# A change to a kernel

A Trainium2 kernel in raw Bass. Each change is traced through the code before it is run; then its result is given, and at the end why.

## The inputs

From the reference program:

~~~python
D_MODEL = 1024
BATCH = 1
SEQ = 512
DEPTH = 1
ATTN_HEAD_DIM = 64
ATTN_WIDTH = D_MODEL // 2
ATTN_HEADS = ATTN_WIDTH // ATTN_HEAD_DIM
GLA_HEADS = 4
GLA_VAL_WIDTH = D_MODEL // 2
GLA_KEY_WIDTH = GLA_VAL_WIDTH // 2
GLA_DK = GLA_KEY_WIDTH // GLA_HEADS
GLA_DV = GLA_VAL_WIDTH // GLA_HEADS
GLA_GATE_RANK = 16
GLA_TAU = 16.0
GLA_CHUNK = 64
MIX_WIDTH = ATTN_WIDTH + GLA_VAL_WIDTH
IN_SPLITS = (ATTN_WIDTH, ATTN_WIDTH, ATTN_WIDTH,
             GLA_KEY_WIDTH, GLA_KEY_WIDTH, GLA_VAL_WIDTH, GLA_VAL_WIDTH, 2 * GLA_GATE_RANK)
IN_WIDTH = sum(IN_SPLITS)
DILATED_BRANCHES = ((128, 1), (512, 4), (2048, 16))
HALF_SPAN = 64
T5_BUCKETS = 32
T5_MAX_DISTANCE = 1024
NEG_INF = -1e30
N_EXPERTS = 32
TOP_K = 4
D_FF = D_MODEL
SWIGLU_LIMIT = 7.0
SWIGLU_ALPHA = 1.702
MOE_BLOCK = 128
NORM_EPS = 1e-5
kernel_name = "hybrid_dilated_attn_gla_moe_encoder"
_drawn_inputs = setup_inputs
def setup_inputs(seed: int = 0) -> dict:
    key = jax.random.key(seed)
    ks = jax.random.split(key, 20)
    f32 = jnp.float32
    nrm = lambda k, shape, s: jax.random.normal(k, shape, f32) * s
    return {
        "x": nrm(ks[0], (BATCH, SEQ, D_MODEL), 1.0),
        "norm1_g": 1.0 + nrm(ks[1], (DEPTH, D_MODEL), 0.02),
        "w_in": nrm(ks[2], (DEPTH, D_MODEL, IN_WIDTH), D_MODEL ** -0.5),
        "rel_bias": nrm(ks[3], (T5_BUCKETS, ATTN_HEADS), 0.5),
        "gla_wg_fwd": nrm(ks[4], (DEPTH, GLA_GATE_RANK, GLA_KEY_WIDTH), GLA_GATE_RANK ** -0.5),
        "gla_bg_fwd": nrm(ks[5], (DEPTH, GLA_KEY_WIDTH), 0.1),
        "gla_wg_bwd": nrm(ks[6], (DEPTH, GLA_GATE_RANK, GLA_KEY_WIDTH), GLA_GATE_RANK ** -0.5),
        "gla_bg_bwd": nrm(ks[7], (DEPTH, GLA_KEY_WIDTH), 0.1),
        "gla_norm_g": 1.0 + nrm(ks[8], (DEPTH, GLA_VAL_WIDTH), 0.02),
        "w_out": nrm(ks[9], (DEPTH, MIX_WIDTH, D_MODEL), MIX_WIDTH ** -0.5),
        "norm2_g": 1.0 + nrm(ks[10], (DEPTH, D_MODEL), 0.02),
        "router_w": nrm(ks[11], (DEPTH, D_MODEL, N_EXPERTS), D_MODEL ** -0.5),
        "router_b": nrm(ks[12], (DEPTH, N_EXPERTS), 0.01),
        "moe_w1": nrm(ks[13], (DEPTH, N_EXPERTS, D_MODEL, 2 * D_FF), D_MODEL ** -0.5),
        "moe_b1": nrm(ks[14], (DEPTH, N_EXPERTS, 2 * D_FF), 0.01),
        "moe_w2": nrm(ks[15], (DEPTH, N_EXPERTS, D_FF, D_MODEL), D_FF ** -0.5),
        "moe_b2": nrm(ks[16], (DEPTH, N_EXPERTS, D_MODEL), 0.01),
        "final_g": 1.0 + nrm(ks[17], (D_MODEL,), 0.02),
    }
def setup_inputs(seed=0):
    import zlib
    import numpy as np
    out = dict(_drawn_inputs(seed))
    spreads = {}
    factors = {'moe_b1': 8.0, 'moe_b2': 8.0, 'final_g': 2.874}
    for name, (base, spread) in spreads.items():
        noise = np.random.default_rng([zlib.crc32(name.encode()), seed]).standard_normal(out[name].shape)
        drawn = base * np.exp(spread * noise) if base else spread * noise
        out[name] = __import__('jax').numpy.asarray(drawn.astype(out[name].dtype))
    for name, factor in factors.items():
        out[name] = (out[name] * factor).astype(out[name].dtype)
    return out
~~~

## The kernel

This version passes the check below. Parts that the changes do not touch are left out, as marked.

~~~python
from contextlib import ExitStack
import numpy as np
import concourse.bass as bass
from concourse import mybir
F32 = mybir.dt.float32
I32 = mybir.dt.int32
U32 = mybir.dt.uint32
ALU = mybir.AluOpType
ACT = mybir.ActivationFunctionType
AX = mybir.AxisListType
P = 128
D, SEQ = 1024, 512
NT, NK = SEQ // P, D // P
HA, DH = 8, 64
NP = HA // 2
HG, DK, DV = 4, 64, 128
CH = 64
NCH = SEQ // CH
RANK, TAU = 16, 16.0
IN_W = 3104
OFF_AQ, OFF_AK, OFF_AV, OFF_GQK, OFF_GV, OFF_GO, OFF_GZ = 0, 512, 1024, 1536, 2048, 2560, 3072
EPS = 1e-5
E, TOPK, FF = 32, 4, 1024
NF = FF // P
LIMIT, ALPHA = 7.0, 1.702
SLOTS = 96
MAXB = E + SEQ * TOPK // SLOTS
COLS = MAXB + 2
GR = 32
NG = SLOTS // GR
NJ = P // GR
THR = (SEQ - 1) // SLOTS
PAD = 4096
NEG = -1e30
REL = 1024
TW = SEQ + 3 * P
CI, CU, CO, CIO, CTH = 0, 128, 256, 384, 480
NCF = CTH + THR
CSEL = 0
CTK = CSEL + NG * P
CJ = CTK + NT * TOPK
NCL = CJ + 1
V1, V2, VB, VG, NV = 0, 8, 16, 20, 24
# ... lines 44 to 62 left out
    nb, exact = 16, 8
# ... lines 64 to 71 left out
ATTENTION_ORDER = (("s", 2), ("pt", 0), ("gT", 0), ("pt", 1), ("pv", 0), ("s", 3), ("pt", 2), ("pv", 1),
# ... lines 73 to 107 left out
def encoder_block(nc, x, norm1_g, norm2_g, bg_f, bg_b, gla_g, w_in, rel_bias, wg_f, wg_b, w_out, router_w, router_b,
                  w1, b1, w2, b2, final_g, const_f, const_late, const_i, const_rel, out):
    ctx = ExitStack()
    def sem(name):
        return ctx.enter_context(nc.semaphore(name))
    ARENA = 24832
    FIXED = 28376
    arena = ctx.enter_context(nc.sbuf_tensor("arena", [P, ARENA], F32))
    fixed = ctx.enter_context(nc.sbuf_tensor("fixed", [P, FIXED], F32))
    def view(buf, at, *shape, parts=P, dt=F32):
        n = int(np.prod(shape))
        a = buf[0:parts, at:at + n]
        if dt is not F32:
            a = a.bitcast(dt)
        if len(shape) == 2:
            a = a.rearrange("p (a b) -> p a b", a=shape[0])
        if len(shape) == 3:
            a = a.rearrange("p (a b c) -> p a b c", a=shape[0], b=shape[1])
        if len(shape) == 4:
            a = a.rearrange("p (a b c d) -> p a b c d", a=shape[0], b=shape[1], c=shape[2])
        return a
    R = [4096 * i for i in range(7)]
# ... lines 130 to 135 left out
    KD, KS = view(arena, R[2], 4, 512), view(arena, R[2] + 2048, 4, 512)
    ST = view(arena, R[0], 4, NCH, DV)
    KN = view(arena, R[1], 4, NT, P)
    AB = view(arena, R[3], 4, 512)
    OS = view(arena, R[3] + 2048, NT, 512)
    WO = view(arena, R[4], NK, D)
    W1 = view(arena, 0, NK, 2 * FF)
    W2 = view(arena, R[4], NF, D)
    at = 0
    def take(n):
        nonlocal at
        at += n
        return at - n
    o_x, o_nt, o_qk, o_av = take(4096), take(4096), take(4096), take(2048)
    o_gqk, o_gv, o_go, o_zt = take(2048), take(2048), take(2048), take(512)
    o_t, o_a = take(4 * TW), take(2048)
    X = view(fixed, o_x, NT, D)
    NTt = view(fixed, o_nt, NK, SEQ)
    MIX = view(fixed, o_nt, NK, SEQ)
    XN = view(fixed, o_qk, NT, D)
    QK = view(fixed, o_qk, NK, SEQ)
    AV = view(fixed, o_av, NT, 512)
    SG = view(fixed, o_av, NT, 512)
    GQ, GK = view(fixed, o_gqk, 2, SEQ), view(fixed, o_gqk + 1024, 2, SEQ)
    GV, GO = view(fixed, o_gv, NT, 512), view(fixed, o_go, NT, 512)
    ZT = view(fixed, o_zt, SEQ, parts=32)
    LP = [view(buf, o, NT, SEQ) for buf, o in (
        (fixed, o_gqk), (fixed, o_nt), (arena, R[4]), (arena, R[4] + 2048),
        (fixed, o_gv), (fixed, o_go), (fixed, o_gqk), (fixed, o_a))]
    PT = [view(arena, R[1] + 2048 * i, NT, SEQ) for i in range(4)]
    RELF = view(fixed, o_go, REL, parts=HA)
    OH = view(fixed, o_gv, REL, parts=33)
    TB = view(fixed, o_t, 4, TW)
    MSQ = view(fixed, o_a, 3, 512)
    HN = view(fixed, o_qk, NT, D)
    HT = view(fixed, o_gqk, 2, NK, P)
    OHT = view(fixed, o_gqk + 3584, NT, TOPK, E)
    OHV = view(fixed, o_nt + 512, NT, TOPK, E)
    MSEL = view(fixed, o_gqk + 4096, NT, E)
    RK = view(fixed, o_nt + 1152, NT, E)
    LG = view(fixed, o_gqk + 4224, NT, E)
    MX = view(fixed, o_gqk + 4352, NT, 8)
    IX = view(fixed, o_gqk + 4384, NT, 8, dt=U32)
    IXF = view(fixed, o_gqk + 4416, NT, 8)
    GT = view(fixed, o_nt + 1504, NT, TOPK)
    RA, SA, OV, CA = (view(fixed, o_nt + 1520 + 16 * i, NT * TOPK) for i in range(4))
    OVC = view(fixed, o_nt + 1584, NT * TOPK, THR)
    CMP = view(fixed, o_nt + 1664, E, THR)
    NB = view(fixed, o_nt + 1824, E)
    BE = view(fixed, o_nt + 1856, E)
    BS = view(fixed, o_nt + 1888, E)
    EF = view(fixed, o_nt + 1920, MAXB, parts=1)
    g4 = view(fixed, o_nt + 1984, NT, 1)
    EC = view(fixed, o_nt + 2048, MAXB, E, parts=1)
    GM = view(fixed, o_nt + 3800, NT, E)
    ONS = view(fixed, o_gqk + 2048, NT * TOPK, SLOTS)
    ONC = view(fixed, o_av, 2, NT * TOPK, COLS)
    T96 = view(fixed, o_av + 1760, 2, COLS, parts=SLOTS)
    XG = view(fixed, o_qk, D, parts=SLOTS)
    XT = view(fixed, o_qk + 1024, NK, SLOTS)
    HB = view(fixed, o_nt, NG, 2 * FF // NJ)
    SGM = view(fixed, o_nt + 1536, NG, FF // NJ)
    ACTV = view(fixed, o_nt + 2304, NG, FF // NJ)
    ATT = view(fixed, o_gqk, NG, 2, NJ, GR)
    YN = view(fixed, o_gqk + 768, NG, D // NJ)
    o_l = o_t + 2304
    CL = view(fixed, o_l, NCL)
    SID = view(fixed, o_l + NCL, NG, COLS, dt=I32)
    GAT = view(fixed, o_l + NCL + NG * COLS, NG, COLS)
    TOK = view(fixed, o_l + NCL + 2 * NG * COLS, COLS, parts=SLOTS, dt=I32)
    B1T = view(fixed, o_t, 2 * FF // NJ)
    B1Q = view(fixed, o_t + 512, 2 * FF // NJ)
    FG = view(fixed, o_a, D)
    CF = view(fixed, take(NCF), NCF)
    CIt = view(fixed, take(2 * P), 2 * P, dt=I32)
    VT = view(fixed, take(NV), NV)
    GI = view(fixed, take(1), 1, parts=SLOTS, dt=I32)
    SI = view(fixed, take(NG), NG, dt=I32)
    GTC = view(fixed, take(NG), NG)
    GMT = view(fixed, o_a + 1024, SEQ, parts=E)
    B2R = view(fixed, o_t + 1024, D, parts=E)
    EG = view(fixed, take(32), 4, NCH)
    st4 = view(fixed, take(NT), NT)
# ... lines 219 to 222 left out
    EMAP = view(fixed, take(64), 64, parts=1, dt=I32)
    RB = view(fixed, take(E), E)
    held = view(fixed, take(3 + NG), 3 + NG)
    RWs = view(fixed, o_t + 2048, NK, E)
    assert at <= FIXED, at
    VRW = view(fixed, o_zt, P, parts=NV)
    RX = view(fixed, o_zt + 128, HA, parts=33)
    WGt = view(fixed, o_t + 3 * FF, 2, 256, parts=32)
    JUNK = view(fixed, o_a, D)
    ident = CF[:, CI:CI + P]
    ones = CF[:, CO:CO + P]
    above = CF[:, CU:CU + P]
    bank = [ctx.enter_context(nc.psum_tensor(f"bank{i}", [P, 512], F32)) for i in range(8)]
    rel_d = nc.dram_tensor("rel_d", [HA, REL], F32)
    hn_d = nc.dram_tensor("hn_d", [SEQ, D], F32)
    sum_d = nc.dram_tensor("sum_d", [SEQ * NJ, D // NJ], F32)
    jobs = pre_jobs()
    index = {name: j for j, (name, _) in enumerate(jobs)}
# ... lines 241 to 247 left out
    def bank_of(name):
        return bank[index[name] % 8]
    def wait_empty(eng, *names):
        most = {}
        for n in names:
            j = index[n]
            most[jobs[j][1]] = max(most.get(jobs[j][1], 0), emptied[j])
        for e, v in most.items():
            eng.wait_ge(bank_empty[e], v)
    def wait_full(eng, name):
        eng.wait_ge(bank_full, index[name] + 1)
# ... lines 259 to 262 left out
    s_relst, s_wo, s_rw = sem("rel_stored"), sem("wout_loaded"), sem("router_loaded")
# ... lines 264 to 266 left out
    s_sq, s_sd, s_xn = sem("squares_summed"), sem("root_taken"), sem("x_normalized")
# ... lines 268 to 277 left out
    s_rw2 = sem("router_scaled")
    s_exg, s_exr = sem("top_logits_ready"), sem("top_exp_ready")
    s_tabr = sem("table_ready")
    s_acc0 = sem("residual_stored")
    s_emap = sem("expert_map_ready")
    s_w1 = [sem(f"w1_slot{k}_loaded") for k in range(NK)]
    s_w2 = [sem(f"w2_slot{k}_loaded") for k in range(NF // 2)]
    s_used = sem("weight_slot_used")
    s_idx, s_gath, s_yst = sem("indices_copied"), sem("tokens_gathered"), sem("y_added")
    s_xtp, s_xt = sem("x_transposed"), sem("xt_ready")
    s_b1 = sem("b1_loaded")
    s_b1p, s_b1z = sem("b1_spread"), sem("b1_buffer_zero")
    s_hf, s_sig, s_act = sem("hidden_full"), sem("sigmoid_ready"), sem("act_ready")
    s_gi, s_gc = sem("glu_input_ready"), sem("gates_copied")
    s_atp, s_at = sem("act_transposed"), sem("act_t_ready")
    s_yf, s_yn = sem("y_full"), sem("y_ready")
# ... lines 294 to 296 left out
    PE_PER_BLOCK = NK + NF // 2
    LATE = 3
    STEPS = 9
# ... lines 300 to 302 left out
    def _(sp):
# ... lines 304 to 315 left out
        def first_w1(slots):
            for k in slots:
                sp.dma_start(W1[:, k, :], w1[0, k * P:(k + 1) * P, :]).then_inc(s_w1[k], 16)
# ... lines 319 to 324 left out
        sp.wait_ge(s_b1z, 1)
        sp.dma_start(B1Q[::GR, :], b1[0, :].rearrange("(j n) -> j n", j=NJ)).then_inc(s_b1, 16)
        sp.dma_start(B2R, b2).then_inc(s_b2, 16)
        wait_full(sp, ("wo", NT - 1, 1))
        for f in range(NF // 2):
            sp.dma_start(W2[:, 2 * f:2 * f + 2, :],
                         w2[0, 2 * f * P:(2 * f + 2) * P, :].rearrange("(a p) n -> p a n", p=P)).then_inc(s_w2[f], 16)
        sp.wait_ge(s_emap, 1)
        blocks = sp.value_load(EMAP[0:1, MAXB:MAXB + 1], min_val=E, max_val=MAXB)
        with sp.Fori(1, blocks) as g:
            e = sp.value_load(EMAP[0:1, bass.ds(g, 1)], min_val=0, max_val=E - 1)
            sp.wait_ge(s_b1p, g)
            sp.dma_start(B1Q[::GR, :], b1[bass.ds(e, 1), :].rearrange("e (j n) -> (e j) n", j=NJ)).then_inc(s_b1, 16)
            for k in range(NK):
                sp.wait_ge(s_used, PE_PER_BLOCK * g - PE_PER_BLOCK + k + 1)
                sp.dma_start(W1[:, k, :],
                             w1[bass.ds(e, 1), k * P:(k + 1) * P, :].rearrange("e p n -> (e p) n")
                             ).then_inc(s_w1[k], 16)
            for f in range(NF // 2):
                sp.wait_ge(s_used, PE_PER_BLOCK * g - PE_PER_BLOCK + NK + f + 1)
                sp.dma_start(W2[:, 2 * f:2 * f + 2, :],
                             w2[bass.ds(e, 1), 2 * f * P:(2 * f + 2) * P, :].rearrange("e (a p) n -> p (e a) n", p=P)
                             ).then_inc(s_w2[f], 16)
        nb = sp.value_load(EMAP[0:1, MAXB:MAXB + 1], min_val=E, max_val=MAXB)
        sp.wait_ge(s_b1p, nb)
        sp.dma_start(B1Q[::GR, :], b1[0, :].rearrange("(j n) -> j n", j=NJ)).then_inc(s_b1, 16)
        sp.wait_ge(s_yst, 48 * nb)
        rows = sum_d.ap().rearrange("(t p j) n -> t p (j n)", p=P, j=NJ)
        for t in range(NT):
            sp.dma_start(X[:, t, :], rows[t]).then_inc(s_yl[t], 16)
        for t in range(NT):
            sp.wait_ge(s_fin, t + 1)
# ... lines 357 to 359 left out
    def _(pe):
        done = [0]
        def begin(name):
            j = index[name]
            assert j == done[0], (name, jobs[done[0]])
            done[0] += 1
            if j >= 8:
                pe.wait_ge(bank_empty[jobs[j - 8][1]], emptied[j - 8])
            return bank[j % 8]
        def full(ins):
            ins.then_inc(bank_full, 1)
# ... lines 371 to 387 left out
        def features(name, w, c):
            b = begin(name)
            for k in range(NK):
                m = pe.matmul(b[:, :], w[:, k, c * P:(c + 1) * P], NTt[:, k, :], start=k == 0, stop=k == NK - 1)
            full(m)
        def tokens(name, w, t):
            b = begin(name)
            for k in range(NK):
                m = pe.matmul(b[:, :], NTt[:, k, t * P:(t + 1) * P], w[:, k, :], start=k == 0, stop=k == NK - 1)
            full(m)
# ... lines 398 to 421 left out
        def attention_scores(i):
            for t in range(NT):
                for hh in range(2):
                    r = slice(DH * hh, DH * hh + DH)
                    b = begin(("s", 2 * i + hh, t))
                    full(pe.matmul(b[:, :], QK[r, i, t * P:(t + 1) * P], QK[r, NP + i, :], start=True, stop=True))
# ... lines 428 to 449 left out
        def scores(t):
            for par in range(2):
                b = begin(("at", t, par))
                r = slice(DK * par, DK * par + DK)
                for fc in range(2):
                    for d in range(2):
                        i = 2 * d + fc
                        n = 2 * fc + d
                        m = pe.matmul(b[:, n * P:(n + 1) * P], KD[r, i, t * P:(t + 1) * P],
                                      QD[r, i, t * P:(t + 1) * P], start=True, stop=True)
                full(m)
# ... lines 461 to 516 left out
        for t in range(NT + 2):
# ... lines 518 to 524 left out
            if t >= 2:
                u = t - 2
                pe.wait_ge(s_rw2, 1)
# ... lines 528 to 532 left out
            if 1 <= t <= NT:
                u = t - 1
                pe.wait_ge(s_xn, NT + u + 1)
                for q in range(2):
                    b = begin(("hT", u, q))
# ... lines 538 to 562 left out
        full(m)
        wait_empty(pe, ("tab",))
        b = begin(("rep",))
        for g in range(NG):
# ... lines 567 to 570 left out
        def x_transposes(n):
            pe.wait_ge(s_gath, n)
            for q in range(2):
                for c in range(4):
                    k = 4 * q + c
                    m = pe.transpose(bank[6 + q][:, c * SLOTS:(c + 1) * SLOTS], XG[:, k * P:(k + 1) * P],
                                     ident[0:SLOTS, 0:SLOTS])
                m.then_inc(s_xtp, 1)
        def hidden(r, k):
            for j in range(NJ):
                m = pe.matmul(bank[r][GR * j:GR * (j + 1), :], XT[:, k, GR * r:GR * (r + 1)],
                              W1[:, k, 512 * j:512 * (j + 1)], start=k == 0, stop=k == NK - 1)
            return m
        def product(r, f2):
            for c in range(2):
                for j in range(NJ):
                    m = pe.matmul(bank[3 + r // 2][GR * j:GR * (j + 1), 256 * (r % 2):256 * (r % 2 + 1)],
                                  ATT[:, r, c, f2, :], W2[:, 2 * f2 + c, 256 * j:256 * (j + 1)],
                                  start=f2 == 0 and c == 0 and r != 1, stop=f2 == NF // 2 - 1 and c == 1,
                                  skip_group_check=True)
            return m
        wait_empty(pe, ("rep",), ("gmT",))
        x_transposes(16)
        blocks = pe.value_load(EMAP[0:1, MAXB:MAXB + 1], min_val=E, max_val=MAXB)
        with pe.Fori(0, blocks) as g:
            pe.wait_ge(s_xt, 2 * g + 2)
            for k in range(NK - LATE):
                pe.wait_ge(s_w1[k], 16 * g + 16)
                for r in range(NG):
                    m = hidden(r, k)
                m.then_inc(s_used, 1)
            for k in range(NK - LATE, NK):
                pe.wait_ge(s_w1[k], 16 * g + 16)
            for r in range(NG):
                for k in range(NK - LATE, NK):
                    m = hidden(r, k)
                    if r == NG - 1:
                        m.then_inc(s_used, 1)
                if r < NG - 1:
                    m.then_inc(s_hf, 1)
            def act_transposes(r):
                pe.wait_ge(s_act, NG * g + r + 1)
                for c in range(2):
                    m = pe.transpose(bank[r][:, c * P:(c + 1) * P], ACTV[:, r, c * P:(c + 1) * P], ident)
                m.then_inc(s_atp, 1)
            act_transposes(0)
            x_transposes(16 * g + 32)
            pe.wait_ge(s_at, NG * g + 1)
            for f2 in range(2):
                pe.wait_ge(s_w2[f2], 16 * g + 16)
                product(0, f2)
            act_transposes(1)
            pe.wait_ge(s_w2[2], 16 * g + 16)
            product(0, 2)
            pe.wait_ge(s_at, NG * g + 2)
            for f2 in range(3):
                product(1, f2)
            pe.wait_ge(s_w2[3], 16 * g + 16)
            product(0, 3)
            act_transposes(2)
            product(1, 3).then_inc(s_yf, 1)
            pe.wait_ge(s_at, NG * g + 3)
            for f2 in range(4):
                product(2, f2).then_inc(s_used, 1)
        nb = pe.value_load(EMAP[0:1, MAXB:MAXB + 1], min_val=E, max_val=MAXB)
        pe.wait_ge(s_yn, NG * nb)
        pe.wait_ge(s_xt, 2 * nb + 2)
        pe.wait_ge(s_b2, 16)
# ... lines 639 to 643 left out
    def _(pool):
# ... lines 645 to 650 left out
        pool.dma_start(WGt[RANK:2 * RANK, 1, :], wg_b).then_inc(s_wg, 16)
        pool.wait_ge(s_sq, NT)
        pool.memset(MSQ[:, 0:2, :], 1.0).then_inc(s_ms, 1)
        pool.wait_ge(s_ms, 3)
        pool.memset(MSQ[:, 0, bass.ds(0, NCH, CH)], 0.0).then_inc(s_ms, 1)
        pool.memset(MSQ[:, 1, bass.ds(CH - 1, NCH, CH)], 0.0).then_inc(s_ms, 1)
        wait_full(pool, ("aqk", 3))
        pool.memset(AB, 0.0).then_inc(s_zero, 1)
        def hold(n):
            pool.tensor_tensor(held[:, 2 + n:3 + n], held[:, 0:1], held[:, 1:2], ALU.add)
        wait_empty(pool, ("s", HA - 1, NT - 1))
        pool.memset(B1Q, 0.0).then_inc(s_b1z, 1)
        last_token, last_row = (pool.to_reg(n - 1) for n in (SEQ, SEQ * NJ))
        pool.wait_ge(s_hst, 16)
        wait_full(pool, ("hT", NT - 1, 1))
        pool.memset(XG, 0.0).then_inc(s_idx, 1)
        pool.wait_ge(s_tabr, 1)
        def gather(column, copied):
            pool.tensor_copy(GI, TOK[:, column]).then_inc(s_idx, 1)
            pool.wait_ge(s_idx, copied)
            hold(NG)
            pool.indirect_dma_start(out=XG, out_offset=None, in_=hn_d.ap(),
                                    in_offset=bass.IndirectOffsetOnAxis(GI, 0),
                                    bounds_check=last_token, oob_is_err=False).then_inc(s_gath, 16)
        gather(slice(0, 1), 2)
        pool.wait_ge(s_xtp, 2)
        gather(slice(1, 2), 3)
        pool.wait_ge(s_tabr, 2)
        pool.wait_ge(s_acc0, 16)
        blocks = pool.value_load(EMAP[0:1, MAXB:MAXB + 1], min_val=E, max_val=MAXB)
        with pool.Fori(0, blocks) as g:
            pool.wait_ge(s_gath, 16 * g + 32)
            pool.wait_ge(s_xtp, 2 * g + 4)
            gather(bass.ds(g + 2, 1), 2 * g + 4)
            pool.tensor_copy(SI, SID[:, :, bass.ds(g, 1)].rearrange("p a b -> p (a b)")).then_inc(s_idx, 1)
            pool.wait_ge(s_idx, 2 * g + 5)
            for r in range(NG):
                pool.wait_ge(s_yn, NG * g + r + 1)
# ... lines 689 to 694 left out
    def _(act):
        chain = [0]
        def link(ins):
            chain[0] += 1
            ins.then_inc(ch_a, 1)
            act.wait_ge(ch_a, chain[0])
        def emptied_by(ins):
            ins.then_inc(bank_empty["a"], 1)
        def plain(name, dst, scale=1.0):
            wait_full(act, name)
            emptied_by(act.activation(dst, bank_of(name)[:, :], ACT.Copy, scale=scale))
# ... lines 706 to 756 left out
        def probs(h):
            act.wait_ge(s_neg, h // 2 + 1)
            for t in range(NT):
                act.activation(LP[h][:, t, :], LP[h][:, t, :], ACT.Exp, bias=mx4[:, h % 4, t:t + 1],
                               accum_out=den4[:, h % 4, t:t + 1]).then_inc(s_p, 1)
            if h < 4:
                act.dma_start(TB[:, h, :], bass.AP(rel_d, (h + 4) * REL, [[1, P], [1, TW]])
                              ).then_inc(s_tb[h], 16)
# ... lines 765 to 775 left out
        def transposed_probs(*heads):
            for h in heads:
                for kb in range(1, NT):
                    plain(("pt", h, kb), PT[h % 4][:, kb, :])
        def attention_out(i):
            plain(("pv", i), MIX[:, i, :])
# ... lines 782 to 797 left out
        act.dma_start(RWs, router_w.rearrange("(k p) e -> p k e", p=P)).then_inc(s_rw, 16)
        act.dma_start(CL, const_late).then_inc(s_rw, 16)
        act.dma_start(RB, bass.AP(router_b.tensor, 0, [[0, P], [1, E]])).then_inc(s_rw, 16)
        def transposed(t):
            wait_full(act, ("hT", t, 1))
            emptied_by(act.activation(HT[:, t % 2, 4:8, :],
                                      bank_of(("hT", t, 1))[:, :].rearrange("p (a b) -> p a b", b=P), ACT.Copy))
        wait_full(act, ("pt", HA - 1, NT - 1))
        for t in range(NT):
            wait_empty(act, ("wo", t, 1))
            act.activation(JUNK, X[:, t, :], ACT.Square, accum_out=st4[:, t:t + 1]).then_inc(s_sq, 1)
            act.wait_ge(s_var, 3 + t)
            act.activation(st4[:, t:t + 1], st4[:, t:t + 1], ACT.Sqrt).then_inc(s_sd, 1)
            if t:
                transposed(t - 1)
        transposed(NT - 1)
        act.wait_ge(s_xn, 2 * NT)
        act.dma_start(hn_d.ap().rearrange("(t p) d -> p t d", p=P), HN).then_inc(s_hst, 16)
        act.dma_start(sum_d.ap().rearrange("(t p j) n -> p t (j n)", p=P, j=NJ), X).then_inc(s_acc0, 16)
        act.wait_ge(s_exg, 1)
        act.activation(GT, GT, ACT.Exp).then_inc(s_exr, 1)
        wait_full(act, ("gmT",))
        emptied_by(act.activation(GMT, bank_of(("gmT",))[0:E, :], ACT.Copy))
        act.dma_start(FG, bass.AP(final_g.tensor, 0, [[0, P], [1, D]])).then_inc(s_fg, 16)
        act.wait_ge(s_emap, 1)
        blocks = act.value_load(EMAP[0:1, MAXB:MAXB + 1], min_val=E, max_val=MAXB)
        with act.Fori(0, blocks) as g:
            def sigmoid(r):
                act.wait_ge(s_gi, NG * g + r + 1)
                act.activation(SGM[:, r, :], HB[:, r, 0:512:2], ACT.Sigmoid, scale=ALPHA).then_inc(s_sig, 1)
            def transposed_act(r):
                act.wait_ge(s_atp, NG * g + r + 1)
                act.activation(ATT[:, r, :, :, :].rearrange("p c j t -> p (c j t)"),
                               bank[r][:, 0:256], ACT.Copy).then_inc(s_at, 1)
            sigmoid(0)
            sigmoid(1)
            transposed_act(0)
            sigmoid(2)
            transposed_act(1)
            transposed_act(2)
            act.wait_ge(s_idx, 2 * g + 4)
            act.wait_ge(s_gc, g + 1)
            for r in range(NG):
                if r < 2:
                    act.wait_ge(s_yf, g + 1)
                else:
                    act.wait_ge(s_used, PE_PER_BLOCK * g + PE_PER_BLOCK)
                act.activation(YN[:, r, :], bank[3 + r // 2][:, 256 * (r % 2):256 * (r % 2 + 1)], ACT.Copy,
                               scale=GTC[:, r:r + 1]).then_inc(s_yn, 1)
# ... lines 847 to 853 left out
    def _(v):
        chain = [0]
        def link(ins):
            chain[0] += 1
            ins.then_inc(ch_v, 1)
            v.wait_ge(ch_v, chain[0])
        def emptied_by(ins):
            ins.then_inc(bank_empty["v"], 1)
        def chunks(a):
            return a.rearrange("p (n c) -> p n c", c=CH)
        def bcast(a, n):
            return a.unsqueeze(len(a.shape)).to_broadcast([*a.shape, n])
        def inv_root(stat, n, nth, k):
            v.tensor_scalar(stat, stat, 1.0 / k, EPS, ALU.mult, ALU.add).then_inc(s_var, 1)
            v.wait_ge(s_sd, nth)
            link(v.reciprocal(stat, stat))
# ... lines 870 to 926 left out
        def normalize(i):
            for h in (2 * i, 2 * i + 1):
                v.wait_ge(s_p, NT * (h + 1))
                v.reciprocal(rden[:, h % 4, :], den4[:, h % 4, :]).then_inc(s_rd, 1)
                v.wait_ge(s_rd, h + 1)
                for t in range(NT):
                    v.tensor_scalar(LP[h][:, t, :], LP[h][:, t, :], rden[:, h % 4, t:t + 1], None,
                                    ALU.mult).then_inc(s_pn, 1)
        def gla_squares(t):
            wait_empty(v, ("o", t, 1))
            link(v.tensor_tensor(MSQ[:, 2, :], OS[:, t, :], OS[:, t, :], ALU.mult))
            link(v.tensor_reduce(st16[:, t, :], MSQ[:, 2, :].rearrange("p (h e) -> p h e", h=HG), AX.X, ALU.add))
# ... lines 939 to 983 left out
        def transposed_probs(*heads):
            for h in heads:
                wait_full(v, ("pt", h, 0))
                emptied_by(v.tensor_copy(PT[h % 4][:, 0, :], bank_of(("pt", h, 0))[:, :]))
# ... lines 988 to 995 left out
        v.wait_ge(s_rw, 48)
        for k in range(NK):
            ins = v.tensor_scalar(RWs[:, k, :], RWs[:, k, :], VT[:, V2 + k:V2 + k + 1], None, ALU.mult)
        ins.then_inc(s_rw2, 1)
        io = CF[:, CIO:CIO + E]
        def top4(t):
            wait_full(v, ("lg", t))
            emptied_by(v.tensor_tensor(LG[:, t, :], bank_of(("lg", t))[:, 0:E], RB, ALU.add))
            wait_empty(v, ("lg", t))
            link(v.max(MX[:, t, :], LG[:, t, :]))
            link(v.max_index(IX[:, t, :], MX[:, t, :], LG[:, t, :]))
            link(v.tensor_copy(IXF[:, t, :], IX[:, t, :]))
            link(v.tensor_tensor(OHT[:, t, :, :], bcast(IXF[:, t, 0:TOPK], E),
                                 io.unsqueeze(1).to_broadcast([P, TOPK, E]), ALU.is_equal))
            v.tensor_reduce(MSEL[:, t, :], OHT[:, t, :, :].rearrange("p k e -> p e k"), AX.X, ALU.add).then_inc(s_dt, 1)
        for t in range(NT + 2):
            if t < NT:
# ... lines 1013 to 1016 left out
                wait_empty(v, ("wo", t, 1))
                v.wait_ge(s_sq, NT + t + 1)
                inv_root(st4[:, t:t + 1], 1, 3 + t, D)
                v.tensor_scalar(HN[:, t, :], X[:, t, :], st4[:, t:t + 1], None, ALU.mult).then_inc(s_xn, 1)
# ... lines 1021 to 1039 left out
        def chosen(dst, by_expert):
            link(v.tensor_tensor(OHV, OHT, by_expert, ALU.mult))
            link(v.tensor_reduce(dst.rearrange("p (t k) -> p t k", t=NT), OHV, AX.X, ALU.add))
# ... lines 1043 to 1059 left out
        v.tensor_tensor(ONC[:, 0, :, :], ONC[:, 0, :, :], bcast(CL[:, CTK:CTK + NT * TOPK], COLS),
                        ALU.mult).then_inc(s_onc, 1)
        link(v.tensor_tensor(OHV, OHT, bcast(GT, E), ALU.mult))
        v.tensor_reduce(GM, OHV.rearrange("p t k e -> p t e k"), AX.X, ALU.add).then_inc(s_gm, 1)
# ... lines 1064 to 1068 left out
        v.tensor_copy(EMAP[:, MAXB:MAXB + 1], BE[0:1, E - 1:E]).then_inc(s_emap, 1)
        wait_full(v, ("tab",))
        emptied_by(v.tensor_copy(T96, bank_of(("tab",))[0:SLOTS, 0:2 * COLS].rearrange("p (a b) -> p a b", a=2)))
        wait_empty(v, ("tab",))
        v.tensor_scalar(TOK, T96[:, 0, :], float(PAD), None, ALU.add).then_inc(s_tabr, 1)
        wait_full(v, ("rep",))
        rep_ = bank_of(("rep",))[:, 0:NG * 2 * COLS].rearrange("p (g a b) -> p g a b", g=NG, a=2)
        v.tensor_scalar(SID, rep_[:, :, 0, :], float(NJ), CL[:, CJ:CJ + 1], ALU.mult, ALU.add).then_inc(s_tabr, 1)
        emptied_by(v.tensor_copy(GAT, rep_[:, :, 1, :]))
        wait_empty(v, ("rep",))
        def gain(q):
            return bcast(VT[:, V2 + 4 * q:V2 + 4 * q + 4], SLOTS)
        def four(b):
            return b[:, 0:4 * SLOTS].rearrange("p (a b) -> p a b", a=4)
        def next_tokens(base, n):
            v.wait_ge(s_b1, n)
            for q in range(2):
                v.wait_ge(s_xtp, base + q + 1)
                v.tensor_tensor(XT[:, 4 * q:4 * q + 4, :], four(bank[6 + q]), gain(q), ALU.mult).then_inc(s_xt, 1)
            v.stream_shuffle(B1T, B1Q, [0] * GR).then_inc(s_b1p, 1)
        v.wait_ge(s_b1z, 1)
        next_tokens(0, 16)
        blocks = v.value_load(EMAP[0:1, MAXB:MAXB + 1], min_val=E, max_val=MAXB)
        before = chain[0]
        with v.Fori(0, blocks) as g:
            steps = [0]
            def step(ins):
                steps[0] += 1
                ins.then_inc(ch_v, 1)
                v.wait_ge(ch_v, STEPS * g + before + steps[0])
            v.wait_ge(s_xt, 2 * g + 2)
            v.wait_ge(s_b1p, g + 1)
            def clamp(r):
                if r < NG - 1:
                    v.wait_ge(s_hf, 2 * g + r + 1)
                else:
                    v.wait_ge(s_used, PE_PER_BLOCK * g + NK)
                z = HB[:, r, :]
                glu, lin = z[:, 0:512:2], z[:, 1:512:2]
                step(v.tensor_tensor(z, bank[r][:, :], B1T, ALU.add))
                v.tensor_scalar(glu, glu, LIMIT, None, ALU.min).then_inc(s_gi, 1)
                step(v.tensor_scalar(lin, lin, LIMIT, -LIMIT, ALU.min, ALU.max))
                v.wait_ge(s_gi, NG * g + r + 1)
                step(v.scalar_tensor_tensor(lin, lin, 1.0, glu, ALU.add, ALU.mult))
            def swiglu(r):
                v.wait_ge(s_sig, NG * g + r + 1)
                v.tensor_tensor(ACTV[:, r, :], HB[:, r, 1:512:2], SGM[:, r, :], ALU.mult).then_inc(s_act, 1)
            for r in range(NG):
                clamp(r)
                swiglu(r)
                if r == 0:
                    v.tensor_copy(GTC, GAT[:, :, bass.ds(g, 1)].rearrange("p a b -> p (a b)")).then_inc(s_gc, 1)
            next_tokens(2 * g + 2, 16 * g + 32)
            assert steps[0] == STEPS
        sums = [0]
        def final_step(ins):
            sums[0] += 1
            ins.then_inc(s_sum, 1)
            v.wait_ge(s_sum, sums[0])
        def add_rows(t):
            v.wait_ge(s_yl[t], 16)
            for n in range(2):
                half = X[:, t, 512 * n:512 * (n + 1)]
                v.wait_ge(s_gb, 2 * t + n + 1)
                ins = v.tensor_tensor(half, bank[2 * t + n][:, :], half, ALU.add)
            ins.then_inc(s_acc, 1)
        def final_norm(t):
            v.wait_ge(s_sq, 2 * NT + t + 1)
            st = st4[:, t:t + 1]
            v.tensor_scalar(st, st, 1.0 / D, EPS, ALU.mult, ALU.add).then_inc(s_var, 1)
            v.wait_ge(s_sd, 7 + t)
            final_step(v.reciprocal(st, st))
            v.scalar_tensor_tensor(X[:, t, :], X[:, t, :], st, FG, ALU.mult, ALU.mult).then_inc(s_fin, 1)
# ... lines 1142 to 1148 left out
def kernel(**inputs):
# ... lines 1150 to 1164 left out
    args = [nc.dram_tensor(f"in_{n}", v.shape, mybir.dt.from_np(v.dtype), kind="ExternalInput").ap()
            for n, v in arrays.items()]
    args.append(nc.dram_tensor("out_y", (SEQ, D), F32, kind="ExternalOutput").ap())
# ... lines 1168 to 1171 left out
~~~

## The check

Each version is built for the chip and then run in the instruction-level simulator with its race detector on. The run must end, and the outputs must be finite and agree with the reference within bounds. A version can fail by a data race, a semaphore race, a deadlock, NaN or inf, wrong values, a read of memory that it has not written, or a refusal by the build. The simulator fills memory that was never written with NaN and refuses most reads of bytes that still belong to an earlier tile.

## Change 1, to the kernel above

~~~diff
--- before.py
+++ after.py
@@ -191,25 +191,24 @@
     ONS = view(fixed, o_gqk + 2048, NT * TOPK, SLOTS)
     ONC = view(fixed, o_av, 2, NT * TOPK, COLS)
     T96 = view(fixed, o_av + 1760, 2, COLS, parts=SLOTS)
-    XG = view(fixed, o_qk, D, parts=SLOTS)
-    XT = view(fixed, o_qk + 1024, NK, SLOTS)
+    XG = view(fixed, o_qk, NG, D // NJ)
+    XT = view(fixed, o_qk + 1024, NG, NK, GR)
     HB = view(fixed, o_nt, NG, 2 * FF // NJ)
     SGM = view(fixed, o_nt + 1536, NG, FF // NJ)
     ACTV = view(fixed, o_nt + 2304, NG, FF // NJ)
-    ATT = view(fixed, o_gqk, NG, 2, NJ, GR)
+    ATT = view(fixed, o_gqk, NG, NF, GR)
     YN = view(fixed, o_gqk + 768, NG, D // NJ)
     o_l = o_t + 2304
     CL = view(fixed, o_l, NCL)
     SID = view(fixed, o_l + NCL, NG, COLS, dt=I32)
     GAT = view(fixed, o_l + NCL + NG * COLS, NG, COLS)
-    TOK = view(fixed, o_l + NCL + 2 * NG * COLS, COLS, parts=SLOTS, dt=I32)
     B1T = view(fixed, o_t, 2 * FF // NJ)
     B1Q = view(fixed, o_t + 512, 2 * FF // NJ)
     FG = view(fixed, o_a, D)
     CF = view(fixed, take(NCF), NCF)
     CIt = view(fixed, take(2 * P), 2 * P, dt=I32)
     VT = view(fixed, take(NV), NV)
-    GI = view(fixed, take(1), 1, parts=SLOTS, dt=I32)
+    GI = view(fixed, o_l + NCL + 2 * NG * COLS, NG, dt=I32)
     SI = view(fixed, take(NG), NG, dt=I32)
     GTC = view(fixed, take(NG), NG)
     GMT = view(fixed, o_a + 1024, SEQ, parts=E)
@@ -229,6 +228,7 @@
     RX = view(fixed, o_zt + 128, HA, parts=33)
     WGt = view(fixed, o_t + 3 * FF, 2, 256, parts=32)
     JUNK = view(fixed, o_a, D)
+    G2 = view(fixed, o_a, D)
     ident = CF[:, CI:CI + P]
     ones = CF[:, CO:CO + P]
     above = CF[:, CU:CU + P]
@@ -275,7 +275,6 @@
     s_p, s_neg = sem("probs_ready"), sem("row_max_ready")
     s_hst = sem("h_stored")
     s_dt, s_ons, s_onc, s_gm = sem("choices_ready"), sem("slot_onehot_ready"), sem("column_onehot_ready"), sem("gates_by_expert_ready")
-    s_rw2 = sem("router_scaled")
     s_exg, s_exr = sem("top_logits_ready"), sem("top_exp_ready")
     s_tabr = sem("table_ready")
     s_acc0 = sem("residual_stored")
@@ -284,12 +283,13 @@
     s_w2 = [sem(f"w2_slot{k}_loaded") for k in range(NF // 2)]
     s_used = sem("weight_slot_used")
     s_idx, s_gath, s_yst = sem("indices_copied"), sem("tokens_gathered"), sem("y_added")
-    s_xtp, s_xt = sem("x_transposed"), sem("xt_ready")
+    s_xt = sem("xt_ready")
+    s_g2 = sem("norm2_row_loaded")
     s_b1 = sem("b1_loaded")
     s_b1p, s_b1z = sem("b1_spread"), sem("b1_buffer_zero")
     s_hf, s_sig, s_act = sem("hidden_full"), sem("sigmoid_ready"), sem("act_ready")
     s_gi, s_gc = sem("glu_input_ready"), sem("gates_copied")
-    s_atp, s_at = sem("act_transposed"), sem("act_t_ready")
+    s_at = sem("act_t_ready")
     s_yf, s_yn = sem("y_full"), sem("y_ready")
     s_b2, s_gb = sem("b2_loaded"), sem("b2_terms_full")
     s_yl = [sem(f"sum{t}_loaded") for t in range(NT)]
@@ -315,7 +315,7 @@
         wait_empty(sp, *[("gT", h) for h in range(HG)])
         def first_w1(slots):
             for k in slots:
-                sp.dma_start(W1[:, k, :], w1[0, k * P:(k + 1) * P, :]).then_inc(s_w1[k], 16)
+                sp.dma_start(W1[:, k, :], w1[0].rearrange("(p k) n -> p k n", k=NK)[:, k, :]).then_inc(s_w1[k], 16)
         first_w1((0, 1, 6, 7))
         wait_full(sp, ("pt", 3, NT - 1))
         sp.dma_start(WO, w_out.rearrange("(k p) n -> p k n", p=P)).then_inc(s_wo, 16)
@@ -328,7 +328,7 @@
         wait_full(sp, ("wo", NT - 1, 1))
         for f in range(NF // 2):
             sp.dma_start(W2[:, 2 * f:2 * f + 2, :],
-                         w2[0, 2 * f * P:(2 * f + 2) * P, :].rearrange("(a p) n -> p a n", p=P)).then_inc(s_w2[f], 16)
+                         w2[0].rearrange("(p f) n -> p f n", f=NF)[:, 2 * f:2 * f + 2, :]).then_inc(s_w2[f], 16)
         sp.wait_ge(s_emap, 1)
         blocks = sp.value_load(EMAP[0:1, MAXB:MAXB + 1], min_val=E, max_val=MAXB)
         with sp.Fori(1, blocks) as g:
@@ -338,12 +338,12 @@
             for k in range(NK):
                 sp.wait_ge(s_used, PE_PER_BLOCK * g - PE_PER_BLOCK + k + 1)
                 sp.dma_start(W1[:, k, :],
-                             w1[bass.ds(e, 1), k * P:(k + 1) * P, :].rearrange("e p n -> (e p) n")
+                             w1[bass.ds(e, 1), :, :].rearrange("e (p k) n -> (e p) k n", k=NK)[:, k, :]
                              ).then_inc(s_w1[k], 16)
             for f in range(NF // 2):
                 sp.wait_ge(s_used, PE_PER_BLOCK * g - PE_PER_BLOCK + NK + f + 1)
                 sp.dma_start(W2[:, 2 * f:2 * f + 2, :],
-                             w2[bass.ds(e, 1), 2 * f * P:(2 * f + 2) * P, :].rearrange("e (a p) n -> p (e a) n", p=P)
+                             w2[bass.ds(e, 1), :, :].rearrange("e (p f) n -> (e p) f n", f=NF)[:, 2 * f:2 * f + 2, :]
                              ).then_inc(s_w2[f], 16)
         nb = sp.value_load(EMAP[0:1, MAXB:MAXB + 1], min_val=E, max_val=MAXB)
         sp.wait_ge(s_b1p, nb)
@@ -524,7 +524,7 @@
                     full(m)
             if t >= 2:
                 u = t - 2
-                pe.wait_ge(s_rw2, 1)
+                pe.wait_ge(s_rw, 16 * (NK + 2))
                 wait_empty(pe, ("hT", u, 0), ("hT", u, 1))
                 b = begin(("lg", u))
                 for k in range(NK):
@@ -568,32 +568,23 @@
                           T96, start=True, stop=True)
         full(m)
         assert done[0] == len(jobs)
-        def x_transposes(n):
-            pe.wait_ge(s_gath, n)
-            for q in range(2):
-                for c in range(4):
-                    k = 4 * q + c
-                    m = pe.transpose(bank[6 + q][:, c * SLOTS:(c + 1) * SLOTS], XG[:, k * P:(k + 1) * P],
-                                     ident[0:SLOTS, 0:SLOTS])
-                m.then_inc(s_xtp, 1)
         def hidden(r, k):
             for j in range(NJ):
-                m = pe.matmul(bank[r][GR * j:GR * (j + 1), :], XT[:, k, GR * r:GR * (r + 1)],
+                m = pe.matmul(bank[r][GR * j:GR * (j + 1), :], XT[:, r, k, :],
                               W1[:, k, 512 * j:512 * (j + 1)], start=k == 0, stop=k == NK - 1)
             return m
         def product(r, f2):
             for c in range(2):
                 for j in range(NJ):
                     m = pe.matmul(bank[3 + r // 2][GR * j:GR * (j + 1), 256 * (r % 2):256 * (r % 2 + 1)],
-                                  ATT[:, r, c, f2, :], W2[:, 2 * f2 + c, 256 * j:256 * (j + 1)],
+                                  ATT[:, r, 2 * f2 + c, :], W2[:, 2 * f2 + c, 256 * j:256 * (j + 1)],
                                   start=f2 == 0 and c == 0 and r != 1, stop=f2 == NF // 2 - 1 and c == 1,
                                   skip_group_check=True)
             return m
         wait_empty(pe, ("rep",), ("gmT",))
-        x_transposes(16)
         blocks = pe.value_load(EMAP[0:1, MAXB:MAXB + 1], min_val=E, max_val=MAXB)
         with pe.Fori(0, blocks) as g:
-            pe.wait_ge(s_xt, 2 * g + 2)
+            pe.wait_ge(s_xt, NG * g + NG)
             for k in range(NK - LATE):
                 pe.wait_ge(s_w1[k], 16 * g + 16)
                 for r in range(NG):
@@ -608,33 +599,19 @@
                         m.then_inc(s_used, 1)
                 if r < NG - 1:
                     m.then_inc(s_hf, 1)
-            def act_transposes(r):
-                pe.wait_ge(s_act, NG * g + r + 1)
-                for c in range(2):
-                    m = pe.transpose(bank[r][:, c * P:(c + 1) * P], ACTV[:, r, c * P:(c + 1) * P], ident)
-                m.then_inc(s_atp, 1)
-            act_transposes(0)
-            x_transposes(16 * g + 32)
-            pe.wait_ge(s_at, NG * g + 1)
-            for f2 in range(2):
-                pe.wait_ge(s_w2[f2], 16 * g + 16)
-                product(0, f2)
-            act_transposes(1)
-            pe.wait_ge(s_w2[2], 16 * g + 16)
-            product(0, 2)
-            pe.wait_ge(s_at, NG * g + 2)
-            for f2 in range(3):
-                product(1, f2)
-            pe.wait_ge(s_w2[3], 16 * g + 16)
-            product(0, 3)
-            act_transposes(2)
-            product(1, 3).then_inc(s_yf, 1)
-            pe.wait_ge(s_at, NG * g + 3)
-            for f2 in range(4):
-                product(2, f2).then_inc(s_used, 1)
+            for r in range(NG):
+                pe.wait_ge(s_at, NG * g + r + 1)
+                for f2 in range(NF // 2):
+                    if r == 0:
+                        pe.wait_ge(s_w2[f2], 16 * g + 16)
+                    m = product(r, f2)
+                    if r == 2:
+                        m.then_inc(s_used, 1)
+                if r == 1:
+                    m.then_inc(s_yf, 1)
         nb = pe.value_load(EMAP[0:1, MAXB:MAXB + 1], min_val=E, max_val=MAXB)
         pe.wait_ge(s_yn, NG * nb)
-        pe.wait_ge(s_xt, 2 * nb + 2)
+        pe.wait_ge(s_xt, NG * nb + NG)
         pe.wait_ge(s_b2, 16)
         for t in range(NT):
             for n in range(2):
@@ -660,27 +637,27 @@
             pool.tensor_tensor(held[:, 2 + n:3 + n], held[:, 0:1], held[:, 1:2], ALU.add)
         wait_empty(pool, ("s", HA - 1, NT - 1))
         pool.memset(B1Q, 0.0).then_inc(s_b1z, 1)
-        last_token, last_row = (pool.to_reg(n - 1) for n in (SEQ, SEQ * NJ))
+        last_row = pool.to_reg(SEQ * NJ - 1)
         pool.wait_ge(s_hst, 16)
         wait_full(pool, ("hT", NT - 1, 1))
         pool.memset(XG, 0.0).then_inc(s_idx, 1)
         pool.wait_ge(s_tabr, 1)
         def gather(column, copied):
-            pool.tensor_copy(GI, TOK[:, column]).then_inc(s_idx, 1)
+            pool.tensor_copy(GI, SID[:, :, column].rearrange("p a b -> p (a b)")).then_inc(s_idx, 1)
             pool.wait_ge(s_idx, copied)
             hold(NG)
-            pool.indirect_dma_start(out=XG, out_offset=None, in_=hn_d.ap(),
-                                    in_offset=bass.IndirectOffsetOnAxis(GI, 0),
-                                    bounds_check=last_token, oob_is_err=False).then_inc(s_gath, 16)
+            for r in range(NG):
+                pool.indirect_dma_start(out=XG[:, r, :], out_offset=None, in_=quarters,
+                                        in_offset=bass.IndirectOffsetOnAxis(GI[:, r:r + 1], 0),
+                                        bounds_check=last_row, oob_is_err=False).then_inc(s_gath, 16)
+        quarters = hn_d.ap().rearrange("t (j n) -> (t j) n", j=NJ)
         gather(slice(0, 1), 2)
-        pool.wait_ge(s_xtp, 2)
+        pool.wait_ge(s_xt, NG)
         gather(slice(1, 2), 3)
-        pool.wait_ge(s_tabr, 2)
         pool.wait_ge(s_acc0, 16)
         blocks = pool.value_load(EMAP[0:1, MAXB:MAXB + 1], min_val=E, max_val=MAXB)
         with pool.Fori(0, blocks) as g:
-            pool.wait_ge(s_gath, 16 * g + 32)
-            pool.wait_ge(s_xtp, 2 * g + 4)
+            pool.wait_ge(s_xt, NG * g + 2 * NG)
             gather(bass.ds(g + 2, 1), 2 * g + 4)
             pool.tensor_copy(SI, SID[:, :, bass.ds(g, 1)].rearrange("p a b -> p (a b)")).then_inc(s_idx, 1)
             pool.wait_ge(s_idx, 2 * g + 5)
@@ -795,7 +772,10 @@
         attention_out(3)
         wait_full(act, ("s", HA - 1, NT - 1))
         act.wait_ge(s_neg, NP)
-        act.dma_start(RWs, router_w.rearrange("(k p) e -> p k e", p=P)).then_inc(s_rw, 16)
+        for c in range(NK):
+            rows = bass.AP(router_w.tensor, (256 * (c // 2) + 4 * (c % 2)) * E, [[E, 4], [8 * E, GR], [1, E]])
+            act.dma_start(RWs[:, c, :], rows).then_inc(s_rw, 16)
+        act.dma_start(G2, bass.AP(norm2_g.tensor, 0, [[0, P], [1, D]])).then_inc(s_g2, 16)
         act.dma_start(CL, const_late).then_inc(s_rw, 16)
         act.dma_start(RB, bass.AP(router_b.tensor, 0, [[0, P], [1, E]])).then_inc(s_rw, 16)
         def transposed(t):
@@ -805,7 +785,7 @@
         wait_full(act, ("pt", HA - 1, NT - 1))
         for t in range(NT):
             wait_empty(act, ("wo", t, 1))
-            act.activation(JUNK, X[:, t, :], ACT.Square, accum_out=st4[:, t:t + 1]).then_inc(s_sq, 1)
+            act.activation(HN[:, t, :], X[:, t, :], ACT.Square, accum_out=st4[:, t:t + 1]).then_inc(s_sq, 1)
             act.wait_ge(s_var, 3 + t)
             act.activation(st4[:, t:t + 1], st4[:, t:t + 1], ACT.Sqrt).then_inc(s_sd, 1)
             if t:
@@ -825,16 +805,8 @@
             def sigmoid(r):
                 act.wait_ge(s_gi, NG * g + r + 1)
                 act.activation(SGM[:, r, :], HB[:, r, 0:512:2], ACT.Sigmoid, scale=ALPHA).then_inc(s_sig, 1)
-            def transposed_act(r):
-                act.wait_ge(s_atp, NG * g + r + 1)
-                act.activation(ATT[:, r, :, :, :].rearrange("p c j t -> p (c j t)"),
-                               bank[r][:, 0:256], ACT.Copy).then_inc(s_at, 1)
-            sigmoid(0)
-            sigmoid(1)
-            transposed_act(0)
-            sigmoid(2)
-            transposed_act(1)
-            transposed_act(2)
+            for r in range(NG):
+                sigmoid(r)
             act.wait_ge(s_idx, 2 * g + 4)
             act.wait_ge(s_gc, g + 1)
             for r in range(NG):
@@ -993,10 +965,8 @@
         transposed_probs(4, 5)
         normalize(3)
         transposed_probs(6, 7)
-        v.wait_ge(s_rw, 48)
-        for k in range(NK):
-            ins = v.tensor_scalar(RWs[:, k, :], RWs[:, k, :], VT[:, V2 + k:V2 + k + 1], None, ALU.mult)
-        ins.then_inc(s_rw2, 1)
+        v.wait_ge(s_rw, 16 * (NK + 2))
+        v.wait_ge(s_g2, 16)
         io = CF[:, CIO:CIO + E]
         def top4(t):
             wait_full(v, ("lg", t))
@@ -1017,7 +987,10 @@
                 wait_empty(v, ("wo", t, 1))
                 v.wait_ge(s_sq, NT + t + 1)
                 inv_root(st4[:, t:t + 1], 1, 3 + t, D)
-                v.tensor_scalar(HN[:, t, :], X[:, t, :], st4[:, t:t + 1], None, ALU.mult).then_inc(s_xn, 1)
+                v.scalar_tensor_tensor(HN[:, t, :].rearrange("p (j k i) -> p j i k", j=NJ, k=NK),
+                                       X[:, t, :].rearrange("p (j i k) -> p j i k", j=NJ, k=NK), st4[:, t:t + 1],
+                                       G2.rearrange("p (j i k) -> p j i k", j=NJ, k=NK),
+                                       ALU.mult, ALU.mult).then_inc(s_xn, 1)
             if t >= 2:
                 top4(t - 2)
             if 1 <= t <= NT:
@@ -1069,25 +1042,19 @@
         v.tensor_copy(EMAP[:, MAXB:MAXB + 1], BE[0:1, E - 1:E]).then_inc(s_emap, 1)
         wait_full(v, ("tab",))
         emptied_by(v.tensor_copy(T96, bank_of(("tab",))[0:SLOTS, 0:2 * COLS].rearrange("p (a b) -> p a b", a=2)))
-        wait_empty(v, ("tab",))
-        v.tensor_scalar(TOK, T96[:, 0, :], float(PAD), None, ALU.add).then_inc(s_tabr, 1)
         wait_full(v, ("rep",))
         rep_ = bank_of(("rep",))[:, 0:NG * 2 * COLS].rearrange("p (g a b) -> p g a b", g=NG, a=2)
         v.tensor_scalar(SID, rep_[:, :, 0, :], float(NJ), CL[:, CJ:CJ + 1], ALU.mult, ALU.add).then_inc(s_tabr, 1)
         emptied_by(v.tensor_copy(GAT, rep_[:, :, 1, :]))
         wait_empty(v, ("rep",))
-        def gain(q):
-            return bcast(VT[:, V2 + 4 * q:V2 + 4 * q + 4], SLOTS)
-        def four(b):
-            return b[:, 0:4 * SLOTS].rearrange("p (a b) -> p a b", a=4)
-        def next_tokens(base, n):
-            v.wait_ge(s_b1, n)
-            for q in range(2):
-                v.wait_ge(s_xtp, base + q + 1)
-                v.tensor_tensor(XT[:, 4 * q:4 * q + 4, :], four(bank[6 + q]), gain(q), ALU.mult).then_inc(s_xt, 1)
+        def next_tokens(n):
+            v.wait_ge(s_gath, 16 * NG * n)
+            for r in range(NG):
+                v.transpose(XT[:, r, :, :].rearrange("p k t -> p (k t)"), XG[:, r, :]).then_inc(s_xt, 1)
+            v.wait_ge(s_b1, 16 * n)
             v.stream_shuffle(B1T, B1Q, [0] * GR).then_inc(s_b1p, 1)
         v.wait_ge(s_b1z, 1)
-        next_tokens(0, 16)
+        next_tokens(1)
         blocks = v.value_load(EMAP[0:1, MAXB:MAXB + 1], min_val=E, max_val=MAXB)
         before = chain[0]
         with v.Fori(0, blocks) as g:
@@ -1096,7 +1063,6 @@
                 steps[0] += 1
                 ins.then_inc(ch_v, 1)
                 v.wait_ge(ch_v, STEPS * g + before + steps[0])
-            v.wait_ge(s_xt, 2 * g + 2)
             v.wait_ge(s_b1p, g + 1)
             def clamp(r):
                 if r < NG - 1:
@@ -1112,13 +1078,17 @@
                 step(v.scalar_tensor_tensor(lin, lin, 1.0, glu, ALU.add, ALU.mult))
             def swiglu(r):
                 v.wait_ge(s_sig, NG * g + r + 1)
-                v.tensor_tensor(ACTV[:, r, :], HB[:, r, 1:512:2], SGM[:, r, :], ALU.mult).then_inc(s_act, 1)
+                v.tensor_tensor(ACTV[:, r, :].rearrange("p (f i) -> p i f", f=NF),
+                                HB[:, r, 1:512:2].rearrange("p (i f) -> p i f", f=NF),
+                                SGM[:, r, :].rearrange("p (i f) -> p i f", f=NF), ALU.mult).then_inc(s_act, 1)
+                v.wait_ge(s_act, NG * g + r + 1)
+                v.transpose(ATT[:, r, :, :].rearrange("p f t -> p (f t)"), ACTV[:, r, :]).then_inc(s_at, 1)
             for r in range(NG):
                 clamp(r)
                 swiglu(r)
                 if r == 0:
                     v.tensor_copy(GTC, GAT[:, :, bass.ds(g, 1)].rearrange("p a b -> p (a b)")).then_inc(s_gc, 1)
-            next_tokens(2 * g + 2, 16 * g + 32)
+            next_tokens(g + 2)
             assert steps[0] == STEPS
         sums = [0]
         def final_step(ins):
~~~

### Trace

**1. Hunks, in order.**
- Views: `XG` becomes [128, 3, 256], `XT` [128, 3, 8, 32], `ATT` [128, 3, 8, 32]; `TOK` goes; `GI` becomes [128, 3] at `o_l + NCL + 2*NG*COLS`.
- `G2` is added at `o_a`, D wide.
- Semaphores: `s_rw2`, `s_xtp`, `s_atp` go; `s_g2` comes.
- SP: W1 and W2 rows are taken as `(p k)` and `(p f)`.
- PE: router wait is `s_rw` 160; x and act transposes go; products run r by r.
- Pool: three gathers per block from `quarters`.
- ACT: eight router DMAs, `G2` DMA, Square into `HN`, transposed copies go.
- DVE: gain and permutation go into `HN`; block transposes make `XT` and `ATT`.

**2. Do the new views fit?** MAXB = 32 + 21 = 53, COLS = 55, NCL = 384 + 16 + 1 = 401. `GI` starts at o_t + 2304 + 401 + 330 = o_t + 3035 and ends at 3038, inside 4·TW = 3584. `WGt` begins at 3072. `XG` covers o_qk+0..768, `XT` 1024..1792. `ATT` ends at o_gqk+768, where `YN` begins. No overlap among live views; one `take(1)` is gone.

**3. G2 against LP[7], JUNK, FG.** All start at `o_a`. Could the G2 DMA overwrite live probabilities of head 7? ACT issues it after `attention_out(3)`, whose `plain` waits for ("pv", 3). That product consumes `PT` of heads 6 and 7, copied from transposes that have read `LP[7]`. Square no longer writes `JUNK` there. DVE waits `s_g2` 16 before reading. FG overwrites the place only after ACT passes `s_xn` 2·NT, the last G2 read. Closed by those waits.

**4. Square into HN.** `HN` shares o_qk with `QK`. ACT has waited for the last ("s", 7, 3), so QK is dead. DVE writes `HN[:, t]` after `s_sq` NT+t+1, so the two writes are ordered.

**5. The HN instruction.** `scalar_tensor_tensor` takes two SBUF tensors, both from partition 0, and a [P,1] pointer. Position j·256 + k·32 + i receives feature j·256 + i·8 + k, with i of 32. The output has three free dims, (256,4), (1,32), (32,8), which cannot be merged. Is that legal? The Trainium skill gives the two-tensor opcode three 3-D patterns and notes that it holds no immediates; it does not say how many dims the form with a scalar has. This remains open as a builder risk.

**6. Router rows.** Column block c of `HN`, position p, is j = c//2, k = 4(c%2) + p//32, i = p%32. The AP starts at row 256(c//2) + 4(c%2) and steps 1 over 4, 8 over 32: the same feature. c = 0, p = 33: k = 1, i = 1, feature 9; AP row 1 + 8 = 9. For c = 7, p = 127: 768 + 7 + 248 = 1023 on both sides. The gain is already in HN, so RWs is rightly unscaled. Source shape is (4,32,32), destination (128,32); both name 4096 elements in the same order. Whether the builder insists on equal shapes is not printed. Count: 8·16 + 32 = 160 = 16·(NK+2), awaited in full by PE and DVE, with no partial wait in printed lines.

**7. Gather.** `SID` is the table's entry times `NJ` plus `CJ`, already the row index of `sum_d`; `quarters` uses the same (t j) rows, so partition 32j+t gets quarter j. `bounds_check` 2047 skips pads; `memset(XG)` supplies defined bytes first, ordered by `s_idx` 2. `s_tabr` 1 is now raised by SID itself, so the removed `s_tabr` 2 loses nothing. Column g+2 reaches at most 54, inside 55.

**8. Block transpose.** The Trainium skill says DVE transposes independent 32×32 blocks. `XG[32j+t, 32k+i]` goes to `XT[32j+i, r, k, t]`, feature (32j+i)·8 + k = p·8 + k. `W1[:, k, :]` holds row p·8 + k. ACTV position f·32+i holds feature i·8+f of a quarter, so `ATT[p, r, f, :]` is p·8+f, matching W2. The dynamic `(e p)` merge has e of size 1 and consistent strides.

**9. Gather counts.** Before the loop: gather(0), then `s_xt` 3, gather(1). `next_tokens(1)` waits `s_gath` 48. Iteration g = 0: DVE waits 96, raises `s_xt` to 6; Pool waits 6, gathers column 2. g = 20: DVE needs 48·22, supplied by columns 0..21; Pool waits 66, raised there. g = nb−1: DVE waits 48(nb+1), `s_xt` ends at 3nb+3, which PE's final wait names. Every next gather follows `s_xt`, hence the previous full `s_gath`, so increments of different blocks cannot mix; this also protects GI and XG in place of the dropped `s_gath` wait.

**10. XT and ATT reuse.** XT is rewritten after clamp(2) waited `s_used` 12g+8, the last hidden matmul. PE reads after `s_xt` 3g+3. ATT[r] is rewritten after clamp(r) of block g saw a later matmul of PE; the skill states matmuls complete in program order, so block g−1's products are done. ACTV to transpose has the `s_act` wait between.

**11. PSUM banks.** Hidden of g+1 rewrites banks 0..2: PE passed `s_at` 3g+3, raised by DVE after its bank reads, each waited through `step`. Banks 3 and 4: was protection against ACT's YN read lost with `transposed_act`? Products of g wait `s_at` 3g+1, DVE had waited `s_sig` 3g+1, and ACT issues that sigmoid after YN of g−1 on its strict FIFO queue. Still ordered. Bank 3: r=0 starts each quadrant, r=1 then finds clear bits at disjoint columns and overwrites. Bank 4 starts with r=2.

**12. Other counts and cycles.** `s_used` per block: 5 + 3 + 4 = 12. `s_yf` comes once, after r=1. STEPS: 3·3 = 9. `s_b1` reaches 16(nb+1) by 1 + (nb−1) + 1 loads. ACT's `s_idx` 2g+4 needs Pool past `s_xt` 3g+6, which needs DVE, sigmoids and PE hidden of g, with the gather of column g+1 and the W1 loads behind them, none of which waits for that `s_idx`: no cycle.

**13. EMAP on PE and Pool.** PE lost `s_gath`, but `wait_empty(("rep",))` follows DVE's EMAP write in DVE order. Pool's `s_tabr` 1 follows it too. Unprinted parts of `logits` and `pre_jobs` may hold further waits; no guess is made.

**14. Weighing.** No printed line gives a race, cycle, stale read or wrong index. The riskiest new access is PE's rewrite of bank 3, closed by `v.wait_ge(s_sig, NG * g + r + 1)`. What remains is builder legality of the three-dim `scalar_tensor_tensor` and the router DMA shapes. A pass is forecast, with a build refusal next.

Verdict before the run: it passes the check (chance of passing: 69 in 100).

### Result

The version was refused by the build.

~~~text
AssertionError: scalar_tensor_tensor: out lowers to [[28376, 128], [256, 4], [1, 32], [32, 8]], which has 3 free dimensions of more than one element; the compiler back end takes at most two besides the partition dimension (contiguous dimensions merge: slice or rearrange the operand so that they do, or issue one scalar_tensor_tensor per outer index) (the compiler back end: "ScalarTensorTensor instruction requires 2D or 3D inputs")
  line 1138, in kernel: encoder_block(nc, *args)
  line 825, in encoder_block: @block.vector
  line 990, in _: v.scalar_tensor_tensor(HN[:, t, :].rearrange("p (j k i) -> p j i k", j=NJ, k=NK),
~~~

## Trying a fix

Step 5 left this open: its three unmergeable dims are the message's [256, 4], [1, 32], [32, 8], and `scalar_tensor_tensor` admits two. One instruction per j drops [256, 4], keeping gain and permutation. The other rearranged output, `ACTV` in `swiglu`, has only i and f.

~~~diff
--- before.py
+++ after.py
@@ -988,8 +988,11 @@
                 v.wait_ge(s_sq, NT + t + 1)
                 inv_root(st4[:, t:t + 1], 1, 3 + t, D)
-                v.scalar_tensor_tensor(HN[:, t, :].rearrange("p (j k i) -> p j i k", j=NJ, k=NK),
-                                       X[:, t, :].rearrange("p (j i k) -> p j i k", j=NJ, k=NK), st4[:, t:t + 1],
-                                       G2.rearrange("p (j i k) -> p j i k", j=NJ, k=NK),
-                                       ALU.mult, ALU.mult).then_inc(s_xn, 1)
+                for j in range(NJ):
+                    part = slice(j * (D // NJ), (j + 1) * (D // NJ))
+                    ins = v.scalar_tensor_tensor(HN[:, t, part].rearrange("p (k i) -> p i k", k=NK),
+                                                 X[:, t, part].rearrange("p (i k) -> p i k", k=NK), st4[:, t:t + 1],
+                                                 G2[:, part].rearrange("p (i k) -> p i k", k=NK),
+                                                 ALU.mult, ALU.mult)
+                ins.then_inc(s_xn, 1)
             if t >= 2:
                 top4(t - 2)
~~~

Each output now has the free dims [1, 32], [32, 8], and both inputs merge to 256 contiguous elements. The four slices are disjoint and cover D. Only the last raises `s_xn`, so its count stays one per t; `add_rows` already signals its last instruction alone. The refusal came while DVE was built, so the later `v.transpose` lines and the simulation are unproved; a hidden fault there is the main risk. Chance of passing: 76 in 100.

The patched version passed the check.

The run confirms the split into four instructions per t, the single `s_xn` increment and the lines built after it; the patched version was not run on a chip. The patch cures the fault for the check and gives up only the single instruction per t. "The other rearranged output" is not quite so: the `v.transpose` outputs `XT` and `ATT` are rearranged too, though each merges into one run. No further place needs mending.

## Why change 1 failed

The rule comes from the build's message: a `scalar_tensor_tensor` operand may keep at most two free dimensions of more than one element after contiguous ones merge. `X` and `G2` step in the same order as they are viewed, so each was already one run of 1024; only the permuted output offended. Before the change, `tensor_scalar` wrote `HN[:, t, :]` as one run, and the router rows and the gain were handled elsewhere.

On a chip. The build refuses this version, so no program exists and nothing reaches a chip.

The trace in hindsight. Step 5 reached the deciding place and left it as a builder risk; step 14 put it below the clean synchronisation and forecast a pass. Step 5 cited the two-tensor layout's three 3-D patterns but did not ask whether such a limit takes in the partition, in which case the output has four dimensions. It also did not reduce `X` and `G2` by the same merging, which would have put the whole burden on the output. An operand at or over such a limit deserved more doubt than a chance of 69 gives it.

Step 6's doubt is settled by the later run: the patched version keeps the router DMAs, with a source of (4,32,32) and a destination of (128,32), and passes. Steps 8 and 9 were likewise borne out there, for the block transposes and the gather counts.

To carry over. For any `scalar_tensor_tensor`, and above all when a layout permutation is folded into it, merge each operand's steps and counts and require at most two free dimensions of more than one element, the limit this message states.
